# A change to a kernel

A Trainium2 kernel in raw Bass. Each change is traced through the code before it is run; then its result is given, and at the end why.

## The inputs

From the reference program:

~~~python
D_MODEL = 1024
BATCH = 1
SEQ = 512
DEPTH = 1
MIX_WIDTH = D_MODEL
MOBA_WIDTH = MIX_WIDTH // 2
MOBA_HEAD_DIM = 64
MOBA_HEADS = MOBA_WIDTH // MOBA_HEAD_DIM
MOBA_BLOCK = 256
MOBA_TOPK = 3
QUERY_CHUNK = 128
GDN_WIDTH = MIX_WIDTH - MOBA_WIDTH
GDN_HEAD_DIM = 128
GDN_HEADS = GDN_WIDTH // GDN_HEAD_DIM
GDN_CONV = 4
GDN_CHUNK = 64
IN_SPLITS = (MOBA_WIDTH,) * 4 + (GDN_WIDTH,) * 4 + (GDN_HEADS, GDN_HEADS)
IN_WIDTH = sum(IN_SPLITS)
RMS_EPS = 1e-6
NEG_INF = -1e30
A_HEADS = 4
A_DK = 128
A_DV = 128
A_CHUNK = 64
A_QK_W = A_HEADS * A_DK
A_V_W = A_HEADS * A_DV
B_HEADS = 8
B_KV_GROUPS = 2
B_HPG = B_HEADS // B_KV_GROUPS
B_HEAD_DIM = 64
B_Q_W = B_HEADS * B_HEAD_DIM
B_KV_W = B_KV_GROUPS * B_HEAD_DIM
CMP_LEN = 32
CMP_STRIDE = 16
CMP_HIDDEN = 256
SEL_LEN = 64
SEL_TOPK = 16
WINDOW = 512
Q_BLOCK = 128
FORCE_SCORE = 1e4
NEG = -1e30
ROPE_THETA = 500000.0
ROT_DIM = B_HEAD_DIM // 4
D_FF = 4 * D_MODEL
EPS = 1e-6
N_IN = int(sum(IN_SIZES))
def setup_inputs(seed=0):
    out = dict(first_inputs(seed))
    for name, value in second_inputs(seed + 1).items():
        if name != "x":
            out[name + "_2"] = value
    return out
def setup_inputs(seed=0):
    import zlib
    import numpy as np
    out = dict(_drawn_inputs(seed))
    spreads = {}
    factors = {'norm1_g_2': 5.4,
     'lb_param_2': 2.814,
     'hgrn_norm_g_2': 8.0,
     'cmp_pe_k_2': 8.0,
     'cmp_pe_v_2': 38.128,
     'cmp_w1_k_2': 2.87,
     'cmp_w2_k_2': 2.875,
     'norm2_g_2': 14.184,
     'final_g_2': 7.791}
    for name, (base, spread) in spreads.items():
        noise = np.random.default_rng([zlib.crc32(name.encode()), seed]).standard_normal(out[name].shape)
        drawn = base * np.exp(spread * noise) if base else spread * noise
        out[name] = __import__('jax').numpy.asarray(drawn.astype(out[name].dtype))
    for name, factor in factors.items():
        out[name] = (out[name] * factor).astype(out[name].dtype)
    return out
~~~

## The kernel

This version passes the check below. Parts that the changes do not touch are left out, as marked.

~~~python
from contextlib import ExitStack
import numpy as np
import concourse.bass as bass
from concourse import mybir
F32 = mybir.dt.float32
F32R = mybir.dt.float32r
I32 = mybir.dt.int32
ALU = mybir.AluOpType
ACT = mybir.ActivationFunctionType
AX = mybir.AxisListType.X
P = 128
T = 512
NT = T // P
D = 1024
KD = D // P
NC = 512
EPS = 1e-6
# ... lines 18 to 25 left out
UPS = 4
D1_SLABS = 3
Q1_SLABS = 4
O1_SLABS = 2
# ... lines 30 to 32 left out
BR_UNITS = 8
# ... lines 34 to 36 left out
U_DZ = U_D1 + UPS * D1_SLABS
U_Q1 = U_DZ + UPS
U_O1 = U_Q1 + UPS * Q1_SLABS
U_B2 = U_O1 + UPS * O1_SLABS
U_AI = U_B2 + UPS * B2_SLABS
U_Q2 = U_AI + UPS
U_GATE = U_Q2 + UPS * Q2_SLABS
U_BR = U_GATE + UPS * GATE_SLABS
U_O2 = U_BR + BR_UNITS
U_FF = U_O2 + UPS * O2_SLABS
SLAB_D1 = 1
SLAB_DZ = SLAB_D1 + D1_SLABS
SLAB_Q1 = SLAB_DZ + 1
SLAB_O1 = SLAB_Q1 + Q1_SLABS
SLAB_B2 = SLAB_O1 + O1_SLABS
SLAB_AI = SLAB_B2 + B2_SLABS
SLAB_Q2 = SLAB_AI + 1
SLAB_GATE = SLAB_Q2 + Q2_SLABS
# ... lines 55 to 58 left out
U_HALF = UPS * FF1_SLABS + 2 * FF2_UNITS
N_UNITS = U_FF + FF_HALVES * U_HALF
SLAB_END = SLAB_FF + FF_HALVES * SLABS_HALF
RING = 4
# ... lines 63 to 113 left out
def two_blocks(nc, units, consts, params, x, w_ba, norm_post, final_g, positions, pe_kv, w1_kv, w2_kv, out):
# ... lines 115 to 119 left out
    with ctx:
# ... lines 121 to 125 left out
        SMALL = sb("small", [P, 384], F32, 14.5)
# ... lines 127 to 129 left out
        X = sb("residual", [P, NT, D], F32, 48)
        ht_hi = sb("ht_hi", [P, KD, T], F32R, 64)
        ht_lo = sb("ht_lo", [P, KD, T], F32R, 80)
        def const(name):
            a, b = CONST_COLS[name]
            return C[:, a:b]
        def param(name, k=0, n=1):
            a = PARAM_COLS[name][0] + k
            return PAR[:, a:a + n]
        ident = const("ident")
# ... lines 140 to 142 left out
        xn = sb("normalized", [P, NT, D], F32, 160)
# ... lines 144 to 148 left out
        diag = sb("rstd_diagonal", [P, T], F32, 204)
# ... lines 150 to 163 left out
        mixed = sb("mixed", [P, NT, D], F32, 96)
        post_w = sb("norm_post_sb", [P, D], F32, 196)
        acc = [nc.alloc_psum_tensor(f"acc{b}", [P, NC], F32) for b in range(4)]
        aux = [nc.alloc_psum_tensor(f"aux{b}", [P, NC], F32) for b in range(4)]
        consts_in, ident_in, params_in = sem("consts_in"), sem("ident_in"), sem("params_in")
        diag_ready, row_summed, row_ready = sem("diag_ready"), sem("row_summed"), sem("row_ready")
# ... lines 170 to 172 left out
        raw_in = [sem(f"raw_in{j}") for j in range(RING)]
# ... lines 174 to 177 left out
        acc_out = [sem(f"acc_out{b}") for b in range(4)]
        dve = sem("dve_step")
        flipped = sem("flipped")
        flip_hi = sem("flip_hi")
        flip_lo = sem("flip_lo")
# ... lines 183 to 199 left out
        def alone(eng):
            eng.sem_inc(wait_passed, 1)
# ... lines 202 to 206 left out
        def weight_piece(pe, unit, j, b, k0, hi, lo, slab, first, last, tokens_out):
# ... lines 208 to 210 left out
            if first:
                pe.wait_ge(acc_out[b], slab)
            for kk in range(2):
                k = k0 + kk
                cols = slice(b * P, (b + 1) * P)
# ... lines 216 to 233 left out
        def slab_in_pieces(pe, unit, hi, lo, slab, tokens_out, units=UPS):
            at = [0]
            def fill(n):
                for p in range(at[0], min(at[0] + n, 4 * units)):
                    j, b = divmod(p, 4)
                    weight_piece(pe, unit + j, j, b, 2 * j, hi, lo, slab, j == 0, j == units - 1, tokens_out)
                at[0] += n
            return fill
# ... lines 242 to 246 left out
        def flip_chunk(pe, source, k, n):
            if n >= 4:
                pe.wait_ge(flip_lo, n - 3)
                pe.wait_ge(flip_hi, n - 3)
            for t in range(NT):
                done = nc.tensor.transpose(aux[k % 4][:, t * P:(t + 1) * P], source(t, k), ident)
            done.then_inc(flipped, 1)
# ... lines 254 to 256 left out
        def residual_chunk(t, k):
            return X[:, t, k * P:(k + 1) * P]
        def weight_unit(pe, unit, j, hi, lo, slab, tokens_out, count):
            pe.wait_ge(flip_lo, count + 2 * j + 2)
            for b in range(4):
                weight_piece(pe, unit + j, j, b, 2 * j, hi, lo, slab, j == 0, j == UPS - 1, tokens_out)
        def opening_slab(pe, unit, slab, tokens_out, count, chunk_ready, rows):
            for k in range(4):
                chunk_ready(k)
                flip_chunk(pe, residual_chunk, k, count + k)
            pe.wait_ge(flip_lo, count + 2)
            fill = slab_in_pieces(pe, unit, ht_hi, ht_lo, slab, tokens_out)
            for k in range(4, KD):
                fill(1)
                chunk_ready(k)
                flip_chunk(pe, residual_chunk, k, count + k)
            weight_unit(pe, unit, 1, ht_hi, ht_lo, slab, tokens_out, count)
            weight_unit(pe, unit, 2, ht_hi, ht_lo, slab, tokens_out, count)
            pe.wait_ge(flip_lo, count + KD)
            pe.wait_ge(consts_in, 16)
            pe.wait_ge(diag_ready, rows + 1)
            nc.tensor.matmul(aux[0][:], const("ones"), diag[:], start=True, stop=True).then_inc(row_summed, 1)
            weight_unit(pe, unit, 3, ht_hi, ht_lo, slab, tokens_out, count)
        def flip_hi_part(act, hi, chunks, count, weight, first=0):
            for k in range(first, chunks):
                act.wait_ge(flipped, count + k + 1)
                nc.scalar.activation(hi[:, k], aux[k % 4][:], ACT.Copy, scale=weight(k)).then_inc(flip_hi, 1)
        def flip_lo_chunk(eng, hi, lo, k, count, weight):
            eng.wait_ge(flip_hi, count + k + 1)
            nc.vector.scalar_tensor_tensor(out=lo[:, k], in0=aux[k % 4][:], scalar=weight(k),
                                           in1=hi[:, k].bitcast(F32), op0=ALU.mult,
                                           op1=ALU.subtract).then_inc(flip_lo, 1)
        def flip_lo_part(eng, hi, lo, chunks, count, weight):
            for k in range(chunks):
                flip_lo_chunk(eng, hi, lo, k, count, weight)
        FLIP1, FLIP_MIXED = 0, KD
        FLIP2 = FLIP_MIXED + KD
        FLIP_A, FLIP_B = FLIP2 + KD, FLIP2 + KD + 4
        FLIP3 = FLIP_B + 4
        def rsqrt(step, v, y, t):
            step(nc.vector.tensor_scalar(y.bitcast(I32), v.bitcast(I32), -0.5, float(0x5f3759df),
# ... lines 298 to 304 left out
        def rstd_diagonal(step):
            for t in range(NT):
                done = nc.vector.tensor_scalar(diag[:, t * P:(t + 1) * P], ident, rstd[:, t:t + 1], None, ALU.mult)
                if t < NT - 1:
                    step(done)
            done.then_inc(diag_ready, 1)
        def rstd_row(eng, rows):
            eng.wait_ge(row_summed, rows + 1)
            nc.vector.tensor_copy(R[:], aux[0][:]).then_inc(row_ready, 1)
            eng.wait_ge(row_ready, rows + 1)
        def small(a, n):
            return SMALL[:, a:a + n]
        ff_scale = small(348, 4)
        ss, rstd, tmp4 = small(0, 4), small(4, 4), small(8, 4)
# ... lines 319 to 325 stand in the diff
        scored = sem("scored")
        biased = sem("biased")
        probs = sem("probs_ready")
        probs_flipped = sem("probs_flipped")
# ... lines 330 to 339 left out
        def attention_on_tensor(pe, first, steps, B, score, values, fill):
            def scores(n):
# ... lines 342 to 349 left out
                score(n, B.scores[n % B.ring][:, :w], slice(t * P, (t + 1) * P), w).then_inc(scored, 1)
            def flip(n):
# ... lines 352 to 354 left out
                for j in range(n % NT + 1):
                    done = nc.tensor.transpose(B.flips[n % len(B.flips)][:, j * P:(j + 1) * P],
                                               B.pr[:, n % B.ring, j * P:(j + 1) * P], ident)
# ... lines 358 to 377 left out
        def attention_on_scalar(act, first, steps, B, beside):
# ... lines 379 to 383 left out
            for n in range(steps + B.lag):
                if n < steps:
# ... lines 386 to 389 left out
                    nc.scalar.activation(B.pr[:, n % B.ring, :w], B.pr[:, n % B.ring, :w], ACT.Exp,
                                         scale=-1.0, bias=nmin[:, m:m + 1],
# ... lines 392 to 395 left out
        def attention_on_vector(eng, first, steps, B, step, stage, parts, opened, bias, gate, result, beside):
# ... lines 397 to 402 left out
            def negate(n):
# ... lines 404 to 408 left out
                nc.vector.tensor_tensor_reduce(
                    out=B.pr[:, n % B.ring, :w], in0=B.scores[n % B.ring][:, :w], in1=bias(n)[:, T - w:],
                    scale=1.0, scalar=3.0e38, op0=ALU.add, op1=ALU.min,
# ... lines 412 to 442 left out
        on = {n: sem(n) for n in names}
# ... lines 444 to 460 left out
        HB = {n: sb(f"hgrn_{n}", [P, T], F32, 160 + 2 * i) for i, n in enumerate(hn)}
# ... lines 462 to 493 left out
        fin_w = sb("final_sb", [P, D], F32, 192)
        sq4 = sb("half_squares", [P, NC], F32, 196)
        last_y = [small(352 + t, 1) for t in range(NT)]
# ... lines 497 to 521 left out
        def hgrn_head_on_tensor(pe, h, fill):
            KD, KT, QL, KL = (HB[f"{n}{h % 2}"] for n in ("KD", "KT", "QL", "KL"))
# ... lines 524 to 529 left out
            for t in range(NT):
                done = nc.tensor.transpose(aux[0][:, t * P:(t + 1) * P], KL[:, t * P:(t + 1) * P], ident)
# ... lines 532 to 534 left out
            for t in range(NT):
                a, m, z = t * P, t * P + CHUNKS, (t + 1) * P
                qd = PB2[:, h]
                nc.tensor.matmul(aux[1][0:CHUNKS, a:m], KD[:, a:m], qd[:, a:m], start=True, stop=True)
                nc.tensor.matmul(aux[1][0:CHUNKS, m:z], KT[:, a:m], qd[:, m:z], start=True, stop=True)
                done = nc.tensor.matmul(aux[1][CHUNKS:P, m:z], KD[:, m:z], qd[:, m:z], start=True, stop=True)
            done.then_inc(on["h_attn"], 1)
            fill(3)
# ... lines 543 to 549 left out
            fill(3)
# ... lines 551 to 558 left out
                    done = nc.tensor.matmul(o, QL[:, t * P:(t + 1) * P], HB["SS"][:, (t - 1) * P:t * P],
                                            start=False, stop=True)
            done.then_inc(on["h_o"], 1)
            if h >= 2:
                for k in range(3):
# ... lines 564 to 571 stand in the diff
                pe.wait_ge(acc_out[b], SLAB_Q2)
            for h in range(HG):
                hgrn_head_on_tensor(pe, h, slab_in_pieces(pe, h * UPS + U_Q2, ht_hi, ht_lo, h + SLAB_Q2, h >= 2))
            fill = slab_in_pieces(pe, U_GATE, ht_hi, ht_lo, SLAB_GATE, False)
            fill(1)
            pe.wait_ge(on["rot_used"], N_ROPED)
            rotate(pe, aux[0], ROPED[-1])
            fill(10)
            for kv in range(2):
# ... lines 581 to 593 left out
                if kv == 0:
                    fill(4)
# ... lines 596 to 598 left out
                    fill(1)
                    pe.wait_ge(flip_lo, FLIP_A + 2)
            pe.wait_ge(flip_lo, FLIP_A + 4)
# ... lines 602 to 605 left out
            gates = [slab_in_pieces(pe, U_GATE + UPS * n, ht_hi, ht_lo, SLAB_GATE + n, False)
# ... lines 607 to 661 left out
            fill = slab_in_pieces(pe, U_O2 + UPS, mt_hi, mt_lo, SLAB_O2 + 1, True)
            fill(6)
            for k in range(4):
                for t in range(NT):
                    if k == 0:
                        pe.wait_ge(acc_out[t], SLAB_O2 + 1)
# ... lines 668 to 670 left out
            for k in range(4, KD):
                for t in range(NT):
                    if k == 4:
                        pe.wait_ge(acc_out[t], SLAB_O2 + 2)
# ... lines 675 to 679 left out
            for f in range(FF_HALVES):
                if f:
                    with pe.Fori(0, FF1_SLABS) as i:
                        weight_slab(pe, i * UPS + (f * U_HALF + U_FF), ht_hi, ht_lo, i + (f * SLABS_HALF + SLAB_FF), False)
                with pe.Fori(0, FF_HALVES - f) as n:
                    weight_slab(pe, n * FF2_UNITS + (f * U_HALF + U_FF + UPS * FF1_SLABS), ff_hi, ff_lo,
                                n + (f * SLABS_HALF + SLAB_FF + FF1_SLABS), True, units=FF2_UNITS,
                                operand=(on["fflo_s"], f * 16 + 1))
            slab, unit, paired = SLAB_END - 1, N_UNITS - FF2_UNITS, FF2_UNITS - 2
# ... lines 689 to 694 left out
        def hgrn_exps_on_scalar(act, h):
# ... lines 696 to 701 left out
            nc.scalar.activation(HB[f"KD{h % 2}"][:], HB["B"][:], ACT.Exp, scale=-1.0).then_inc(on["h_exps"], 1)
# ... lines 703 to 713 left out
            nc.scalar.activation(HB["SQ"][:], aux[3][:], ACT.Square).then_inc(on["h_oa"], 1)
        def act_second(act):
            act.dma_start(pos[:], positions).then_inc(pos_in, 16)
            flip_hi_part(act, ht_hi, 4, FLIP2, lambda k: param("norm1", k))
            act.wait_ge(on["post_done"], 12)
# ... lines 719 to 725 stand in the diff
                act.wait_ge(acc_out[b], SLAB_AI)
            nc.scalar.activation(PB2[:, 4:8], PB2[:, 4:8], ACT.Tanh, scale=0.5).then_inc(on["h_th"], 1)
            act.wait_ge(on["h_th"], 1)
            act.wait_ge(on["lb_done"], 1)
            for h in range(HG):
                nc.scalar.activation(LF[:, h], PB2[:, 4 + h], ACT.Ln, scale=c1[:, h:h + 1],
                                     bias=c2[:, h:h + 1]).then_inc(on["h_lf"], 1)
            hgrn_exps_on_scalar(act, 0)
            hgrn_exps_on_scalar(act, 1)
            for b in range(4):
                wait_bank(act, b, SLAB_AI, U_AI + UPS - 1)
                nc.scalar.activation(VH[:, b], acc[b][:], ACT.Copy, scale=rstd[:, b:b + 1]).then_inc(acc_out[b], 1)
# ... lines 738 to 744 left out
            for h in range(HG):
# ... lines 746 to 748 left out
                for b in range(4):
                    wait_bank(act, b, h + SLAB_Q2, h * UPS + (U_Q2 + UPS - 1))
                    if h >= 2:
                        nc.scalar.activation(PA2[:, h - 1, b], acc[b][:], ACT.Copy,
                                             scale=rstd[:, b:b + 1]).then_inc(acc_out[b], 1)
                    else:
                        nc.scalar.activation(PB2[:, h * 4 + (8 + b)], acc[b][:], ACT.Copy).then_inc(acc_out[b], 1)
# ... lines 756 to 760 left out
            for b in range(4):
                act.wait_ge(acc_out[b], SLAB_GATE)
# ... lines 763 to 801 left out
            def gates_tanh(n, gate, at):
                for b in range(4):
                    act.wait_ge(acc_out[b], SLAB_GATE + n + 1)
                nc.scalar.activation(gate[:, at:at + 4], gate[:, at:at + 4], ACT.Tanh,
                                     scale=0.5).then_inc(on["gate_tanh"], 1)
# ... lines 807 to 812 left out
            flip_hi_part(act, yb_hi, 4, FLIP_B, lambda k: 1.0)
            with act.Fori(0, 2) as s:
                for b in range(4):
                    act.wait_ge(on["m_merged"], s * 4 + (b + 1))
                    nc.scalar.activation(mt_hi[:, s * 4 + b], gate_b[:, s * 4 + b], ACT.Copy, scale=0.5)\
                        .then_inc(on["mt_hi_s"], 1)
            flip_hi_part(act, ht_hi, KD, FLIP3, lambda k: param("norm2", k))
            for t in range(NT):
                act.wait_ge(acc_out[t], SLAB_FF)
                nc.scalar.activation(xn[:, t], X[:, t], ACT.Square,
                                     accum_out=ss[:, t:t + 1]).then_inc(on["x3_squares"], 1)
            with act.Fori(0, FF_HALVES) as f:
                with act.Fori(0, FF1_SLABS) as i:
                    for b in range(4):
                        act.wait_ge(on["fflo_s"], f * 16 + i * 4 + 1)
                        wait_bank(act, b, f * SLABS_HALF + i + SLAB_FF, f * U_HALF + i * UPS + (U_FF + UPS - 1))
                        nc.scalar.activation(ff_r[:, b], acc[b][:], ACT.Relu).then_inc(acc_out[b], 1)
                    for b in range(4):
# ... lines 831 to 848 stand in the diff
            V = nc.vector
            def mean_root(squares):
                eng.wait_ge(squares, NT)
                step(V.tensor_scalar(ss, ss, 1.0 / D, EPS, ALU.mult, ALU.add))
                rsqrt(step, ss, rstd, tmp4)
            def rotary_tables():
# ... lines 855 to 857 left out
                step(V.tensor_scalar(ang, turns, const("inv_freq"), None, ALU.mult))
                for s, quarter in ((0, 0.25), (1, 0.0)):
                    red = rope[:, s]
                    step(V.tensor_scalar(turns, ang, float(1 / (2 * np.pi)), quarter, ALU.mult, ALU.add))
# ... lines 862 to 864 left out
                    for part in TWO_PI_PARTS[1:]:
                        step(V.scalar_tensor_tensor(out=red, in0=turns, scalar=-float(part), in1=red,
                                                    op0=ALU.mult, op1=ALU.add))
                    if s == 0:
                        step(V.tensor_scalar(red, red, float(np.pi / 2), None, ALU.add))
                    done = V.tensor_scalar(red, red, 3.1415925, -3.1415925, ALU.min, ALU.max)
# ... lines 871 to 882 stand in the diff
                    wait_bank(eng, b, i + SLAB_B2, i * UPS + (U_B2 + UPS - 1))
                    V.tensor_tensor(PB2[:, i * 4 + b], acc[b][:], R[:], ALU.mult).then_inc(acc_out[b], 1)
            feature_slab_out(0)
            V.tensor_tensor(c1, param("lb", 0, 4), param("lb", 4, 4), ALU.subtract).then_inc(on["lb_in"], 1)
# ... lines 887 to 893 left out
            for b in range(4):
                eng.wait_ge(acc_out[b], SLAB_AI)
# ... lines 896 to 907 left out
            def hgrn_gates_on_vector(h):
                B, E, KD, KT, QL, KL = HB["B"], HB["E"], *(HB[f"{n}{h % 2}"] for n in ("KD", "KT", "QL", "KL"))
# ... lines 910 to 940 left out
            def hgrn_head_on_vector(h):
# ... lines 942 to 962 left out
                V.tensor_reduce(heads(h_ss)[:, :, one], HB["SQ"][:].rearrange("p (t d) -> p t d", t=NT),
                                AX, ALU.add).then_inc(on["h_summed"], 1)
            hgrn_gates_on_vector(0)
            hgrn_gates_on_vector(1)
            for h in range(HG):
# ... lines 968 to 974 left out
                if h == 2:
                    for b in range(4):
                        eng.wait_ge(acc_out[b], SLAB_Q2 + 2)
# ... lines 978 to 1012 left out
            def scale_gate(n, b, gate, at):
                wait_bank(eng, b, SLAB_GATE + n, U_GATE + UPS * n + UPS - 1)
                V.tensor_tensor(gate[:, at + b], acc[b][:], R[:], ALU.mult).then_inc(acc_out[b], 1)
# ... lines 1016 to 1076 left out
            def branch_a_out(s, b):
# ... lines 1078 to 1081 left out
                V.scalar_tensor_tensor(out=chunk, in0=chunk, scalar=1.0, in1=acc[b][:], op0=ALU.add,
                                       op1=ALU.mult).then_inc(acc_out[b], 1)
# ... lines 1084 to 1109 left out
            with eng.Fori(0, 2) as s:
                for b in range(4):
                    both = gate_b[:, s * 4 + b]
                    wait_bank(eng, b, s + (SLAB_BR + 2), s * 2 + (U_BR + 5))
                    V.scalar_tensor_tensor(out=TM[:, b % 2], in0=both, scalar=1.0, in1=acc[b][:], op0=ALU.add,
                                           op1=ALU.mult).then_inc(acc_out[b], 1)
                    eng.wait_ge(acc_out[b], s + (SLAB_BR + 3))
# ... lines 1117 to 1120 left out
            def add_to_residual(slab, last_unit, n, scale=None):
                for b in range(4):
                    wait_bank(eng, b, slab, last_unit)
                    cols = X[:, b, n * NC:(n + 1) * NC] if isinstance(n, int) else X[:, b, bass.ts(n, NC)]
                    if scale is None:
                        V.tensor_tensor(cols, cols, acc[b][:], ALU.add).then_inc(acc_out[b], 1)
                    else:
                        V.scalar_tensor_tensor(out=cols, in0=acc[b][:], scalar=scale[:, b:b + 1], in1=cols,
                                               op0=ALU.mult, op1=ALU.add).then_inc(acc_out[b], 1)
            for i in range(O2_SLABS):
                add_to_residual(i + SLAB_O2, i * UPS + (U_O2 + UPS - 1), i)
                for k in range(4 * i, 4 * i + 4):
                    flip_lo_chunk(eng, ht_hi, ht_lo, k, FLIP3, lambda k: param("norm2", k))
            mean_root(on["x3_squares"])
            step(V.tensor_tensor(ff_scale, rstd, rstd, ALU.mult))
            for f in range(FF_HALVES):
                with eng.Fori(0, FF1_SLABS) as i:
                    for b in range(4):
                        eng.wait_ge(acc_out[b], f * SLABS_HALF + i + (SLAB_FF + 1))
                        V.tensor_tensor(ff_s[:, b], ff_r[:, b], ff_r[:, b], ALU.mult).then_inc(on["square_s"], 1)
                    for b in range(4):
                        eng.wait_ge(on["ffhi_s"], f * 16 + i * 4 + (b + 1))
                        V.tensor_tensor(ff_lo[:, i * 4 + b], ff_s[:, b], ff_hi[:, i * 4 + b].bitcast(F32),
                                        ALU.subtract).then_inc(on["fflo_s"], 1)
                with eng.Fori(0, FF_HALVES - f) as n:
# ... lines 1146 to 1154 stand in the diff
            new = slice(NC, D)
            def add_half(t):
# ... lines 1157 to 1187 stand in the diff
        @block.sync
        def _(sp):
            rows = x.rearrange("(t p) d -> p t d", p=P)
            def columns_in(q):
                cols = slice(q * 2 * P, (q + 1) * 2 * P)
                sp.dma_start(X[:, :, cols], rows[:, :, cols]).then_inc(x_in[q], 16)
            def unit_in(j):
                sp.dma_start(raw[:, j].rearrange("p k n -> p (k n)"), units[j]).then_inc(raw_in[j], 16)
# ... lines 1196 to 1201 left out
            sp.wait_ge(x_in[2], 16)
            unit_in(2)
            sp.wait_ge(x_in[3], 16)
            sp.dma_start(C[:, P:], consts[:, P:]).then_inc(consts_in, 16)
            unit_in(3)
            sp.dma_start(wba[:].rearrange("p k n -> p (k n)"), w_ba).then_inc(small_in, 16)
            keys_first = U_O1 // RING + 1
            def units_in(first, last):
                with sp.Fori(first, last) as i:
                    for j in range(RING):
                        sp.wait_ge(w_split, i * RING + (j - RING + 1))
                        sp.dma_start(raw[:, j].rearrange("p k n -> p (k n)"),
                                     units[i * RING + j]).then_inc(raw_in[j], 16)
            units_in(1, keys_first)
            for pair in range(4):
                sp.wait_ge(on["k_split_1"], pair + 1)
                turned = others_turned if pair else first_turned
                sp.dma_start(kt1[0:DH, pair].bitcast(F32), ks1[DH:P, pair].bitcast(F32)).then_inc(turned, 16)
                sp.dma_start(kt1[DH:P, pair].bitcast(F32), ks1[0:DH, pair].bitcast(F32)).then_inc(turned, 16)
            units_in(keys_first, N_UNITS // RING)
            sp_rest(sp)
        @block.gpsimd
        def _(pool):
            def split(unit, i, j, reused, pieces):
# ... lines 1226 to 1232 left out
                if pieces == 1:
                    done = nc.gpsimd.tensor_tensor(w_lo[:, slot], raw[:, j], w_hi[:, slot].bitcast(F32), ALU.subtract)
                else:
                    for kk in range(2):
                        for first in (0, NC // 2):
                            cols = slice(first, first + NC // 2)
# ... lines 1239 to 1244 stand in the diff
                    pool.wait_ge(biased, MOBA + NT * (head + 1))
                    nc.gpsimd.tensor_scalar(bias[:], bias[:], 0.25, None, ALU.mult).then_inc(alibi_scaled, 1)
                    t = head - 2
                    if t >= 0:
                        if t == 0:
                            pool.wait_ge(on["go_rs_ready"], 1)
                        nc.gpsimd.tensor_tensor(GO[:, t], GO[:, t], spread(go_rs[:, t * HG:(t + 1) * HG], DG),
                                                ALU.mult).then_inc(on["go_scaled"], 1)
                        pool.wait_ge(on["go_scaled"], t + 1)
                        nc.gpsimd.tensor_tensor(DZ[:, t], DZ[:, t], GO[:, t].rearrange("p h d -> p (h d)"),
# ... lines 1255 to 1265 stand in the diff
                for h in range(HG):
                    done = nc.tensor.matmul(bank[:, h * P:(h + 1) * P], left(h), right(h), start=start, stop=stop)
                return done
            pe.wait_ge(on["tg_ready"], n + 1)
            nc.tensor.matmul(aux[0][:], const("ones"), G["TG"][:], start=True, stop=True)
            nc.tensor.matmul(aux[1][:], const("ones"), G["IB"][:], start=True, stop=True).then_inc(on["row_sums"], 1)
            fill(1)
# ... lines 1273 to 1276 left out
            fill(5)
            pe.wait_ge(on["u0"], n + 1)
            for h in range(HG):
                done = nc.tensor.transpose(aux[0][:, h * P:(h + 1) * P], G["U"][:, h], ident)
            done.then_inc(on["t0"], 1)
            fill(1)
            pe.wait_ge(on["t0_out"], n + 1)
            for m in range(6):
# ... lines 1285 to 1289 left out
                fill(1)
# ... lines 1291 to 1298 left out
            fill(1)
# ... lines 1300 to 1315 left out
        def _(pe):
            for count in (*acc_ready, scored):
                pe.sem_inc(count, 1)
# ... lines 1319 to 1329 left out
            fill = slab_in_pieces(pe, U_DZ, ht_hi, ht_lo, SLAB_DZ, True)
# ... lines 1331 to 1347 left out
            nc.tensor.matmul(aux[2][:, 16:32], const("ones"), gcol, start=True,
                             stop=True).then_inc(on["gate_cols"], 1)
            fill(2)
            pe.wait_ge(on["gate_done"], 1)
            for by_token in (False, True):
                with pe.Fori(2 * by_token, 2 * by_token + 2) as n:
                    fill = slab_in_pieces(pe, n * UPS + U_Q1, ht_hi, ht_lo, n + SLAB_Q1, by_token)
                    delta_tile_on_tensor(pe, n, fill)
            for b in range(4):
                pe.wait_ge(acc_out[b], SLAB_O1)
# ... lines 1358 to 1374 left out
        def delta_tile_on_scalar(act, n):
# ... lines 1376 to 1385 left out
            nc.scalar.activation(G["WN"][:], aux[0][:], ACT.Copy, scale=-1.0).then_inc(on["wn_out"], 1)
# ... lines 1387 to 1389 left out
        def _(act):
            for count in (*acc_out, on["conv_silu"]):
                act.sem_inc(count, 1)
# ... lines 1393 to 1398 left out
            for t in range(NT):
                nc.scalar.activation(xn[:, t], X[:, t], ACT.Square,
                                     accum_out=ss[:, t:t + 1]).then_inc(on["x_squares"], 1)
# ... lines 1402 to 1411 left out
            nc.scalar.activation(heads(beta), bv[:, :, 0:4], ACT.Tanh, scale=0.5).then_inc(on["ba_tanh"], 1)
            nc.scalar.activation(nega, param("a_log", 0, HG), ACT.Exp).then_inc(on["ba_tanh"], 1)
            nc.scalar.activation(t32[:, 0:16], t32[:, 0:16], ACT.Exp, scale=-1.0).then_inc(on["ba_exps"], 1)
            act.wait_ge(on["ba_exps"], 1)
            nc.scalar.activation(t32[:, 16:32], t32[:, 0:16], ACT.Ln, bias=1.0).then_inc(on["sp_log"], 1)
# ... lines 1417 to 1427 left out
            for b in range(4):
                wait_bank(act, b, SLAB_DZ, U_DZ + UPS - 1)
                nc.scalar.activation(DZ[:, b], acc[b][:], ACT.Silu, scale=rstd[:, b:b + 1]).then_inc(acc_out[b], 1)
# ... lines 1431 to 1435 left out
            def tile_on_scalar(n, by_token):
                delta_tile_on_scalar(act, n)
                for b in range(4):
                    wait_bank(act, b, n + SLAB_Q1, n * UPS + (U_Q1 + UPS - 1))
                    if by_token:
                        nc.scalar.activation(PA[:, n + -2, b], acc[b][:], ACT.Copy,
                                             scale=rstd[:, b:b + 1]).then_inc(acc_out[b], 1)
                    else:
                        nc.scalar.activation(PB[:, n * 4 + (12 + b)], acc[b][:], ACT.Copy).then_inc(acc_out[b], 1)
# ... lines 1445 to 1452 left out
            for b in range(4):
                act.wait_ge(acc_out[b], SLAB_O1)
            nc.scalar.activation(Z1, Z1, ACT.Silu).then_inc(on["z_silu"], 1)
            nc.scalar.activation(small(364, 1), rstd[:, 0:1], ACT.Exp, scale=0.0)
            squares_of_tile(NT - 1)
            act.wait_ge(on["o_out"], NT + 1)
# ... lines 1459 to 1470 stand in the diff
            step = Steps(eng, dve)
            for count in (values_used, on["g_reduced"], on["o_out"], on["rot_used"], on["h_summed"],
                          on["mt_lo_s"], on["fflo_s"]):
                eng.sem_inc(count, 1)
            V = nc.vector
            def row_norm(squares, n, width):
                step(V.tensor_scalar(ss, ss, 1.0 / width, EPS, ALU.mult, ALU.add))
                rsqrt(step, ss, rstd, tmp4)
            eng.wait_ge(params_in, 16)
            for k in range(4):
                flip_lo_chunk(eng, ht_hi, ht_lo, k, FLIP1, lambda k: param("norm_pre", k))
            eng.wait_ge(on["x_squares"], NT)
            row_norm(ss, NT, D)
            eng.wait_ge(ident_in, 16)
            rstd_diagonal(step)
            for k in range(4, KD):
                flip_lo_chunk(eng, ht_hi, ht_lo, k, FLIP1, lambda k: param("norm_pre", k))
# ... lines 1488 to 1496 left out
            for i in step.loop(3, 12):
                for b in range(4):
                    wait_bank(eng, b, i + SLAB_D1, i * UPS + (U_D1 + UPS - 1))
                    V.tensor_tensor(PB[:, i * 4 + b], acc[b][:], R[:], ALU.mult).then_inc(acc_out[b], 1)
                for b in range(4):
                    eng.wait_ge(acc_out[b], i + (SLAB_D1 + 1))
# ... lines 1503 to 1537 left out
            for n in range(8):
                eng.wait_ge(on["g_copy"] if n < 4 else on["g_square"], n + 1 if n < 4 else n - 3)
                V.tensor_reduce(sums[:, n // 4, :, n % 4], sq[:], AX, ALU.add).then_inc(on["g_reduced"], 1)
# ... lines 1541 to 1556 left out
            def delta_tile_on_vector(n, beside, after_solved, last):
# ... lines 1558 to 1570 left out
                V.tensor_tensor(G["U"][:], each_head(ident), G["MA0"][:], ALU.subtract).then_inc(on["u0"], 1)
# ... lines 1572 to 1632 left out
            for b in range(4):
                eng.wait_ge(acc_out[b], SLAB_Q1 + 2)
            def open_attention(n):
# ... lines 1636 to 1641 left out
                step(V.tensor_copy(alibi[0][:], const("alibi")))
                step(V.tensor_scalar(alibi[1][:], const("alibi"), 0.5, None, ALU.mult))
# ... lines 1644 to 1649 left out
            def beside(n):
                if n == 2:
                    squares_summed(NT - 1, slice((NT - 1) * HG, NT * HG))
                if n == 3:
                    eng.wait_ge(on["z_silu"], 1)
                if n == 5:
                    step(V.tensor_scalar(go_ss, go_ss, 1.0 / DG, EPS, ALU.mult, ALU.add))
                    rsqrt(step, go_ss, go_rs, t32[:, 0:16])
                    eng.sem_inc(on["go_rs_ready"], 1)
            attention_on_vector(eng, MOBA, STEPS, moba_banks, step, moba_stage, 5, 5, moba_bias, None,
# ... lines 1660 to 1683 stand in the diff
    import concourse.bacc as bacc
    from concourse.bass_utils import run_bass_kernel_spmd
    a = {k: np.asarray(v) for k, v in inputs.items()}
    w, w2 = a["w_in"][0], a["w_in_2"][0]
    q2 = w2[:, 2048:2560].reshape(D, 2, 4, DH).transpose(0, 2, 1, 3).reshape(D, NC)
    kv = w2[:, 2560:3328]
    gate = w2[:, 3352:5400]
    at = lambda m, *starts: [m[:, c:c + NC] for c in starts]
    slabs = at(w, 2048, 2560, 3072, 3584, 0, 512, 1024, 1536)
    slabs += at(a["w_out"][0], 0, NC)
# ... lines 1694 to 1697 left out
    slabs += at(gate, 0, NC, D, D + NC)
    slabs += at(a["w_br_a_2"][0], 0, NC) + at(a["w_br_b_2"][0], 0, NC)
    slabs += [a["w_out_2"][0][:, n:n + NC] for n in (0, NC)]
    for f in range(FF_HALVES):
        half = slice(f * FF // 2, (f + 1) * FF // 2)
        slabs += [a["w_ff1_2"][0][:, half][:, i * NC:(i + 1) * NC] for i in range(FF1_SLABS)]
        slabs += [a["w_ff2_2"][0][half, n:n + NC] for n in (0, NC)]
# ... lines 1705 to 1709 left out
    put("norm1", by_partition(a["norm1_g_2"][0]))
# ... lines 1711 to 1741 left out
~~~

## The check

Each version is built for the chip and then run in the instruction-level simulator with its race detector on. The run must end, and the outputs must be finite and agree with the reference within bounds. A version can fail by a data race, a semaphore race, a deadlock, NaN or inf, wrong values, a read of memory that it has not written, or a refusal by the build. The simulator fills memory that was never written with NaN and refuses most reads of bytes that still belong to an earlier tile.

## Change 1, to the kernel above

~~~diff
--- before.py
+++ after.py
@@ -319,7 +319,7 @@
         beta, gcol, ba, rkq, ssq = small(16, 16), small(32, 16), small(48, 32), small(80, 32), small(112, 32)
         eg, egl, dl, c_bk = small(144, 16), small(160, 16), small(176, 16), small(192, 16)
         c_kbg, c_kdec, c_rq = small(208, 16), small(224, 16), small(240, 16)
-        half_ss = small(340, 8)
+        half_ss, eps_col, deviation = small(340, 8), small(365, 1), small(366, 4)
         go_ss, go_rs, t32, nega = small(272, 16), small(288, 16), small(304, 32), small(336, 4)
         nmin, psum_, rs8 = small(0, 16), small(48, 16), small(80, 16)
         q_staged = sem("q_staged")
@@ -564,8 +564,36 @@
                     rotate(pe, aux[k], ROPED[3 * (h - 2) + k])
             fill(6)
         def pe_second(pe):
-            opening_slab(pe, U_B2, SLAB_B2, False, FLIP2,
-                         lambda k: pe.wait_ge(on["post_done"], (4, 8, 12, 12)[k // 2]), 1)
+            pe.wait_ge(flip_hi, FLIP2 - 2)
+            pe.wait_ge(flip_lo, FLIP2 - 2)
+            for t in range(NT):
+                pe.wait_ge(on["post_done"], t + 1)
+                for k in range(2):
+                    done = nc.tensor.transpose(aux[k][:, t * P:(t + 1) * P], residual_chunk(t, k), ident)
+                    if t == NT - 1:
+                        done.then_inc(flipped, 1)
+            fill = slab_in_pieces(pe, U_B2, ht_hi, ht_lo, SLAB_B2, False)
+            pe.wait_ge(flip_lo, FLIP2 + 2)
+            fill(2)
+            pe.wait_ge(on["post_done"], 2 * NT)
+            flip_chunk(pe, residual_chunk, 2, FLIP2 + 2)
+            flip_chunk(pe, residual_chunk, 3, FLIP2 + 3)
+            fill(2)
+            pe.wait_ge(on["post_done"], 3 * NT)
+            flip_chunk(pe, residual_chunk, 4, FLIP2 + 4)
+            flip_chunk(pe, residual_chunk, 5, FLIP2 + 5)
+            pe.wait_ge(flip_lo, FLIP2 + 4)
+            for k in (6, 7):
+                fill(1)
+                flip_chunk(pe, residual_chunk, k, FLIP2 + k)
+            fill(2)
+            pe.wait_ge(flip_lo, FLIP2 + 6)
+            fill(4)
+            pe.wait_ge(flip_lo, FLIP2 + 8)
+            fill(1)
+            pe.wait_ge(diag_ready, 2)
+            nc.tensor.matmul(aux[0][:], const("ones"), diag[:], start=True, stop=True).then_inc(row_summed, 1)
+            fill(3)
             weight_slab(pe, U_B2 + UPS, ht_hi, ht_lo, SLAB_B2 + 1, False)
             weight_slab(pe, U_AI, ht_hi, ht_lo, SLAB_AI, True)
             for b in range(4):
@@ -719,7 +747,14 @@
             for t in range(NT):
                 nc.scalar.activation(xn[:, t], X[:, t], ACT.Square,
                                      accum_out=ss[:, t:t + 1]).then_inc(on["x2_squares"], 1)
-            flip_hi_part(act, ht_hi, KD, FLIP2, lambda k: param("norm1", k), first=4)
+                if t == 1:
+                    flip_hi_part(act, ht_hi, 6, FLIP2, lambda k: param("norm1", k), first=4)
+                if t == 2:
+                    flip_hi_part(act, ht_hi, 7, FLIP2, lambda k: param("norm1", k), first=6)
+            flip_hi_part(act, ht_hi, KD, FLIP2, lambda k: param("norm1", k), first=7)
+            act.wait_ge(on["x2_squares"], NT)
+            nc.scalar.activation(deviation, ss, ACT.Sqrt, scale=1.0 / D,
+                                 bias=eps_col).then_inc(on["x2_squares"], 1)
             act.wait_ge(on["lb_in"], 1)
             nc.scalar.activation(c1, c1, ACT.Tanh, scale=0.5).then_inc(on["lb_tanh"], 1)
             for b in range(4):
@@ -831,18 +866,24 @@
                         act.wait_ge(on["square_s"], f * 16 + i * 4 + (b + 1))
                         nc.scalar.activation(ff_hi[:, i * 4 + b], ff_s[:, b], ACT.Copy).then_inc(on["ffhi_s"], 1)
             act.dma_start(fin_w[:], final_g).then_inc(fin_in, 16)
+            nc.scalar.activation(small(364, 1), rstd[:, 0:1], ACT.Sqrt, scale=0.0)
             def squares_of_half(n, t):
                 act.wait_ge(acc_out[t], SLAB_END - 1 + n)
                 nc.scalar.activation(sq4[:], X[:, t, n * NC:(n + 1) * NC], ACT.Square,
                                      accum_out=half_ss[:, 4 * n + t:4 * n + t + 1]).then_inc(on["x4_squares"], 1)
-                act.wait_ge(on["x4_squares"], n * NT + t + 1)
-            for t in range(NT):
-                squares_of_half(0, t)
-            for t in range(NT):
-                squares_of_half(1, t)
+                act.wait_ge(on["x4_squares"], n * (NT + t) + t + 1)
+            def first_half_scaled(t):
                 act.wait_ge(on["last_scale"], t + 1)
                 nc.scalar.activation(xn[:, t, 0:NC], xn[:, t, 0:NC], ACT.Copy,
                                      scale=last_y[t]).then_inc(on["final_s"], 1)
+            for t in range(NT):
+                squares_of_half(0, t)
+            for t in range(NT):
+                squares_of_half(1, t)
+                nc.scalar.activation(deviation[:, t:t + 1], half_ss[:, 4 + t:5 + t], ACT.Sqrt, scale=1.0 / D,
+                                     bias=half_ss[:, t:t + 1]).then_inc(on["x4_squares"], 1)
+                if t:
+                    first_half_scaled(t - 1)
         TWO_PI_PARTS = (6.28125, 2029.0 / 2 ** 20, 2 * np.pi - 6.28125 - 2029.0 / 2 ** 20)
         ROUND = 1.5 * 2 ** 23
         def dve_second(eng, step):
@@ -871,12 +912,11 @@
                     if s == 0:
                         step(done)
                 done.then_inc(on["trig_in"], 1)
-            for k in range(2, 4):
+            for k in range(2, KD):
                 flip_lo_chunk(eng, ht_hi, ht_lo, k, FLIP2, lambda k: param("norm1", k))
-            mean_root(on["x2_squares"])
+            eng.wait_ge(on["x2_squares"], NT + 1)
+            step(V.reciprocal(rstd, deviation))
             rstd_diagonal(step)
-            for k in range(4, KD):
-                flip_lo_chunk(eng, ht_hi, ht_lo, k, FLIP2, lambda k: param("norm1", k))
             rstd_row(eng, 1)
             def feature_slab_out(i):
                 for b in range(4):
@@ -1146,9 +1186,8 @@
                     add_to_residual(f * SLABS_HALF + n + (SLAB_FF + FF1_SLABS),
                                     f * U_HALF + n * FF2_UNITS + (U_FF + UPS * FF1_SLABS + FF2_UNITS - 1), n, ff_scale)
             eng.wait_ge(fin_in, 16)
-            step(V.tensor_scalar(fin_w[:], fin_w[:], -1.0 / 8192, None, ALU.mult))
             eng.wait_ge(on["x4_squares"], NT)
-            step(V.tensor_scalar(half_ss[:, 0:4], half_ss[:, 0:4], D * EPS, None, ALU.add))
+            step(V.tensor_scalar(half_ss[:, 0:4], half_ss[:, 0:4], 1.0 / D, EPS, ALU.mult, ALU.add))
             for t in range(NT):
                 eng.wait_ge(acc_out[t], SLAB_END - 1)
                 step(V.tensor_tensor(xn[:, t, 0:NC], X[:, t, 0:NC], fin_w[:, 0:NC], ALU.mult))
@@ -1157,31 +1196,27 @@
                 wait_bank(eng, t, SLAB_END - 1, N_UNITS - 1)
                 V.scalar_tensor_tensor(out=X[:, t, new], in0=acc[t][:], scalar=ff_scale[:, t:t + 1], in1=X[:, t, new],
                                        op0=ALU.mult, op1=ALU.add).then_inc(acc_out[t], 1)
-            def root(t):
-                v, h, y = ss[:, t:t + 1], tmp4[:, t:t + 1], last_y[t]
-                eng.wait_ge(on["x4_squares"], NT + t + 1)
-                step(V.tensor_scalar(v, half_ss[:, t:t + 1], half_ss[:, 4 + t:5 + t], 1.0 / D, ALU.add, ALU.mult))
-                step(V.tensor_scalar(y.bitcast(I32), v.bitcast(I32), -0.5, float(0x5f3759df),
-                                     ALU.mult, ALU.add))
-                for three in (3.0, 12.0, 768.0):
-                    step(V.scalar_tensor_tensor(out=h, in0=v, scalar=y, in1=y, op0=ALU.mult, op1=ALU.mult))
-                    done = V.scalar_tensor_tensor(out=y, in0=h, scalar=-three, in1=y, op0=ALU.add, op1=ALU.mult)
-                    if three < 768.0:
-                        step(done)
-                done.then_inc(on["last_scale"], 1)
-            add_half(0)
-            for t in range(NT):
-                root(t)
-                if t < NT - 1:
-                    add_half(t + 1)
+            def scaled(t):
+                eng.wait_ge(on["x4_squares"], NT + 2 * t + 2)
+                V.reciprocal(last_y[t], deviation[:, t:t + 1]).then_inc(on["last_scale"], 1)
                 eng.wait_ge(on["last_scale"], t + 1)
                 V.scalar_tensor_tensor(out=xn[:, t, new], in0=X[:, t, new], scalar=last_y[t], in1=fin_w[:, new],
                                        op0=ALU.mult, op1=ALU.mult).then_inc(on["final_n"], 1)
+            for t in range(NT):
+                add_half(t)
+                if t:
+                    scaled(t - 1)
+            scaled(NT - 1)
+            V.tensor_scalar(xn[:, NT - 1, 0:NC], xn[:, NT - 1, 0:NC], last_y[NT - 1], None,
+                            ALU.mult).then_inc(on["final_n"], 1)
         def sp_rest(sp):
             rows = out.rearrange("(t p) d -> p t d", p=P)
             for t in range(NT):
-                sp.wait_ge(on["final_s"], t + 1)
-                sp.wait_ge(on["final_n"], t + 1)
+                if t < NT - 1:
+                    sp.wait_ge(on["final_s"], t + 1)
+                    sp.wait_ge(on["final_n"], t + 1)
+                else:
+                    sp.wait_ge(on["final_n"], NT + 1)
                 sp.dma_start(rows[:, t], xn[:, t]).then_inc(stored, 16)
             sp.wait_ge(stored, 16 * NT)
         block = ctx.enter_context(nc.Block())
@@ -1239,6 +1274,8 @@
                             done = nc.gpsimd.tensor_tensor(w_lo[:, slot, kk, cols], raw[:, j, kk, cols],
                                                            w_hi[:, slot, kk, cols].bitcast(F32), ALU.subtract)
                 done.then_inc(w_split, 1)
+            def after_mid_norm():
+                pool.wait_ge(on["post_done"], NT)
             def beside_attention():
                 for head in range(H1 - 2):
                     bias = alibi[head % 2]
@@ -1255,11 +1292,14 @@
                                                 ALU.mult).then_inc(on["go_done"], 1)
             for j in range(RING):
                 split(j, 0, j, j >= PARTS, 1)
-            for first, last, pieces in ((UPS, U_O1, 4), (U_O1, U_O1 + RING, 4), (U_O1 + RING, U_O2, 4), (U_O2, N_UNITS, 1)):
+            for first, last, pieces in ((UPS, U_O1, 4), (U_O1, U_O1 + RING, 4), (U_O1 + RING, U_B2, 4), (U_B2, U_B2 + RING, 4),
+                                          (U_B2 + RING, U_O2, 4), (U_O2, N_UNITS, 1)):
                 with pool.Fori(first // RING, last // RING) as i:
                     for j in range(RING):
                         if first == U_O1 and j == PARTS:
                             beside_attention()
+                        if first == U_B2 and j == 1:
+                            after_mid_norm()
                         split(i * RING + j, i, j, True, pieces)
         def delta_tile_on_tensor(pe, n, fill):
             def per_head(bank, left, right, start=True, stop=True):
@@ -1459,12 +1499,18 @@
             act.dma_start(post_w[:], norm_post).then_inc(post_in, 16)
             attention_on_scalar(act, MOBA, STEPS, moba_banks, lambda n: None)
             flip_hi_part(act, ht_hi, KD, FLIP_MIXED, lambda k: param("gdn_norm") if k >= 4 else 1.0)
+            nc.scalar.activation(small(364, 1), rstd[:, 0:1], ACT.Sqrt, scale=0.0)
             for n in range(O1_SLABS):
                 for b in range(4):
                     wait_bank(act, b, n + SLAB_O1, n * UPS + (U_O1 + UPS - 1))
                     nc.scalar.activation(xn[:, b, n * NC:(n + 1) * NC], acc[b][:], ACT.Square,
                                          accum_out=half_ss[:, 4 * n + b:4 * n + b + 1])\
                         .then_inc(on["mixed_squares"], 1)
+                    if n:
+                        act.wait_ge(acc_out[3], SLAB_O1 + 1)
+                        act.wait_ge(on["mixed_squares"], 4 + 2 * b + 1)
+                        nc.scalar.activation(deviation[:, b:b + 1], half_ss[:, 4 + b:5 + b], ACT.Sqrt, scale=1.0 / D,
+                                             bias=half_ss[:, b:b + 1]).then_inc(on["mixed_squares"], 1)
             act_second(act)
         @block.vector
         def _(eng):
@@ -1660,24 +1706,28 @@
                                 lambda n: Z1[:, n % NT, n // NT * DH:(n // NT + 1) * DH], beside)
             flip_lo_part(eng, ht_hi, ht_lo, KD, FLIP_MIXED, lambda k: param("gdn_norm") if k >= 4 else 1.0)
             eng.wait_ge(post_in, 16)
-            for n in range(O1_SLABS):
-                cols = slice(n * NC, (n + 1) * NC)
-                for b in range(4):
-                    eng.wait_ge(on["mixed_squares"], 4 * n + b + 1)
-                    V.tensor_tensor(mixed[:, b, cols], acc[b][:], post_w[:, cols], ALU.mult)\
-                        .then_inc(acc_out[b], 1)
-            step(V.tensor_reduce(ss, half_ss.rearrange("p (n t) -> p t n", n=2), AX, ALU.add))
-            row_norm(ss, NT, D)
-            for first, last in ((0, 256), (256, 512), (512, 1024)):
+            step(V.memset(eps_col, EPS))
+            for b in range(4):
+                eng.wait_ge(on["mixed_squares"], b + 1)
+                if b == 3:
+                    step(V.tensor_scalar(half_ss[:, 0:4], half_ss[:, 0:4], 1.0 / D, EPS, ALU.mult, ALU.add))
+                V.tensor_tensor(mixed[:, b, 0:NC], acc[b][:], post_w[:, 0:NC], ALU.mult).then_inc(acc_out[b], 1)
+            def residual_part(t, first, last):
+                V.scalar_tensor_tensor(out=X[:, t, first:last], in0=mixed[:, t, first:last], scalar=rstd[:, t:t + 1],
+                                       in1=X[:, t, first:last], op0=ALU.mult,
+                                       op1=ALU.add).then_inc(on["post_done"], 1)
+            for t in range(NT):
+                eng.wait_ge(on["mixed_squares"], 4 + 2 * t + 1)
+                step(V.tensor_tensor(mixed[:, t, NC:], acc[t][:], post_w[:, NC:], ALU.mult))
+                eng.wait_ge(on["mixed_squares"], 4 + 2 * t + 2)
+                V.reciprocal(rstd[:, t:t + 1], deviation[:, t:t + 1]).then_inc(acc_out[t], 1)
+                eng.wait_ge(acc_out[t], SLAB_B2)
+                residual_part(t, 0, 256)
+            for k in range(2):
+                flip_lo_chunk(eng, ht_hi, ht_lo, k, FLIP2, lambda k: param("norm1", k))
+            for first, last in ((256, 512), (512, 1024)):
                 for t in range(NT):
-                    if first == 0:
-                        eng.wait_ge(acc_out[t], SLAB_B2)
-                    V.scalar_tensor_tensor(out=X[:, t, first:last], in0=mixed[:, t, first:last], scalar=rstd[:, t:t + 1],
-                                           in1=X[:, t, first:last], op0=ALU.mult,
-                                           op1=ALU.add).then_inc(on["post_done"], 1)
-                if first == 256:
-                    for k in range(2):
-                        flip_lo_chunk(eng, ht_hi, ht_lo, k, FLIP2, lambda k: param("norm1", k))
+                    residual_part(t, first, last)
             eng.wait_ge(on["post_done"], 12)
             dve_second(eng, step)
 def kernel(**inputs):
~~~

### Trace

1. Hunks in order.
   - SMALL gains `eps_col` (column 365) and `deviation` (366..369), beside `half_ss` (340..347).
   - `pe_second` replaces `opening_slab` with hand-ordered transposes and fills (aux0..3, `flipped`, `flip_lo`, `post_done`).
   - `act_second` interleaves the `ss` squares with flips 4..7 and adds a Sqrt into `deviation` with a fifth `x2_squares`.
   - The ACT tail has a dummy Sqrt on column 364, a Sqrt per token tile on `x4_squares`, and `first_half_scaled` for tiles 0..2 only.
   - `dve_second` runs flips 2..7 and then a reciprocal.
   - The DVE tail scales `half_ss` by 1/D plus EPS, drops the -1/8192 factor, and uses `scaled(t)`.
   - SP waits `final_n` 5 for the last tile.
   - Pool splits its unit loops at U_B2 and waits `post_done` 4.
   - The ACT O1 evacuation adds Sqrt with `mixed_squares`.
   - The DVE O1 evacuation is reordered, with `acc_out` raised by a reciprocal.

2. SMALL columns. 369 lies inside 384. The visible neighbours are `ff_scale` 348..351, `last_y` 352..355 and the dummy at 364. Some small() names (c1, c2, `h_ss`) are in left-out lines, so an overlap with those cannot be tested. Each new column is written before use: `eps_col` by `step(V.memset(eps_col, EPS))`, `deviation` by ACT's Sqrt.

3. O1 counts on `mixed_squares`. ACT n=0 gives 1..4. At n=1, bank b's Square gives 4+2b+1 and its Sqrt 4+2b+2: 5,6 for b=0, 9,10 for b=2, 11,12 for b=3. DVE waits b+1, then 4+2t+1 and 4+2t+2, so these match. All increments come from ACT, so no foreign increment can meet a wait.

4. Does Sqrt read `half_ss[:, b]` before the 1/D and EPS scaling? DVE does the scaling under `step` at b == 3, before the tensor_tensor that raises `acc_out[3]` to SLAB_O1+1. ACT's `act.wait_ge(acc_out[3], SLAB_O1 + 1)` therefore follows it. DVE scales only after `mixed_squares` 4, when all four columns exist. The radicand is second/D + first/D + EPS, as intended. `half_ss[:, 4+b]` is read after ACT's wait on its own Square.

5. Can that wait close a cycle? ACT is then past Square(n=1, b=0). DVE's release of bank 3 needs only `mixed_squares` 4, already given. PE's next slab needs `acc_out[b]` = SLAB_O1+1, which DVE gives bank by bank. No cycle.

6. Bank release to B2. The reciprocal raises `acc_out[t]` to SLAB_O1+2 = SLAB_B2 (O1_SLABS = 2). The DVE read of `acc[t]` is in the preceding `step(...)`, and ACT's Square on it finished before `mixed_squares` 4+2t+1. PE cannot write the bank under either reader. The ACT and DVE reads of one bank are separated by the same wait, so there is no collision.

7. DVE read-after-write. The Trainium skill's Vector engine page says the drain does not make a same-engine read-after-write safe. `residual_part(t, 0, 256)` reads `rstd[:, t]` and part of the first half of `mixed`. `eng.wait_ge(acc_out[t], SLAB_B2)` waits on the reciprocal itself, and bank t's earlier `mixed` write made the preceding increment on that semaphore. The second half of `mixed` is stepped. ACT's dummy read of `rstd[:, 0:1]` precedes the Squares in a strict-FIFO queue, whose Sqrt count the DVE awaits before writing `rstd`.

8. `pe_second`, first two chunks. FLIP2 = 16. Chunks 16 and 17 use aux0 and aux1, last held by chunks 12 and 13, which need `flip_lo` 14. The code waits `FLIP2 - 2` = 14 on both semaphores. At t=0 `post_done` is 1, meaning X[:,0,0:256] is ready, exactly chunks 0 and 1. At t=3 each transpose raises `flipped`, to 17 and 18.

9. Remaining chunks. Chunks 2,3 (256..511) wait `post_done` 8; chunks 4..7 wait 12. `flip_chunk(4)` waits 17 on both flip counts, chunk 5 waits 18, chunk 6 19, chunk 7 20, so each reused bank is drained.
   Fills are 2+2+1+1+2+4+1+3 = 16 pieces. Pieces 0..3 (chunks 0,1) follow `flip_lo` 18; 4..7 follow 20; 8..11 follow 22; 12..15 follow 24. The row-sum matmul uses aux0 after 24, and chunk 4 was its last content. `diag_ready` 2 equals the old rows+1. The dropped `consts_in` wait was already met by PE in the first opening slab, where `opening_slab` waits `consts_in` 16.

10. Is there a cycle among the three engines here? ACT flips 0..3, waits `post_done` 12, squares 0 and 1, flips 4,5, squares 2, flips 6, squares 3, flips 7, then Sqrt. DVE flips 0,1, finishes `post_done` 12, flips 2..7, and only then waits `x2_squares` 5. PE's flip of chunk 6 needs `flip_lo` 20, i.e. DVE's chunks 2,3, whose hi parts ACT made before waiting on `post_done`. ACT flip 4 needs `flipped` 21, for which PE needs `flip_lo` 18. The order is consistent. DVE writes the diagonal after flip 7, and PE then sums.

11. `x2_squares`: four squares, then ACT waits NT before the Sqrt over `ss`, giving 5. `eps_col` was stepped before `post_done`, on which ACT waited. Overwriting `deviation` follows DVE's older reads through `post_done` 12. Overwriting ht_hi follows the O1 matmuls, which complete in order on PE before `flipped` rises.

12. Pool. U_B2 differs from U_O1 by 8, and the region sizes shown are multiples of 4 (U_D1 itself is left out). The new ranges join end to end. The wait on `post_done` 4 sits before unit U_B2+1. DVE reaches 4 using only units below U_B2, all split by then; PE's transposes of chunks 0 to 5 precede its use of U_B2+1. No cycle.

13. The tail. `x4_squares`: n=0 gives 1..4; n=1 gives 5,6 / 7,8 / 9,10 / 11,12. ACT's own wait is `n * (NT + t) + t + 1`: for n=1, t=0 gives 5, t=2 gives 9, t=3 gives 11. Correct. DVE waits NT+2t+2 = 6, 8, 10, 12.
   The bias `half_ss[:, t]` is scaled under `step` before `add_half(0)`; ACT's square for tile t waits `acc_out[t]` = SLAB_END, raised by `add_half(t)`.
   The extra dummy reads `rstd` after the `square_s` waits, which follow the last `mean_root`.

14. Interlock of the tail. ACT at t=1 needs `add_half(1)`, issued before `scaled(0)`; then `first_half_scaled(0)` needs `last_scale` 1, given by `scaled(0)` from count 6. For t=3, `first_half_scaled(2)` needs `scaled(2)`, issued after `add_half(3)`. Then `scaled(3)` needs 12, given by ACT before its last scaling. It drains.
   DVE's read of X's new half follows its own write through ACT's `acc_out[t]` wait.

15. Stores. `final_s` reaches 3 and `final_n` 4, then 5 from DVE's tile-3 first half. That reads a stepped `xn` and awaited `last_y[3]`. SP waits `final_n` 5 for tile 3, covering both halves. The result is X·fin_w/deviation; the removed -1/8192 belonged to the removed constants 3, 12, 768: their rounds scale the root by a fixed negative factor, so both must go together, and both do.

16. Values and legality. Sqrt takes per-partition bias pointers on ScalarE, which the engine allows. The Trainium skill's ScalarE page measures sqrt at 58 ULP at most, a few 1e-6 relative, applied per row.

17. Weighing. No wait count, bank handover or ordering was found broken. The riskiest new access is Sqrt's bias read of `half_ss[:, b]` beside DVE's in-place scaling; `act.wait_ge(acc_out[3], SLAB_O1 + 1)` closes it. What remains is the unseen SMALL layout and numeric margin. The forecast is a pass.

Verdict before the run: it passes the check (chance of passing: 86 in 100).

### Result

The version passed the check. It also gave the right result on a Trainium2 chip.

## Why change 1 passed

A near version failed with a semaphore race:

~~~text
SemaphoreRace: DVE (I-10061) increments semaphore 239:final_s from 3 to 4 and is not ordered after SP (I-278)'s wait for it >= 3, which can be met by Activation (I-7319) (incremented it to 3) and also by this update: on hardware the wait may pass after either.
~~~

From that version to this one:

~~~diff
--- before.py
+++ after.py
@@ -1208,11 +1208,14 @@
                     scaled(t - 1)
             scaled(NT - 1)
-            step(V.tensor_scalar(xn[:, NT - 1, 0:NC], xn[:, NT - 1, 0:NC], last_y[NT - 1], None, ALU.mult))
-            eng.sem_inc(on["final_s"], 1)
+            V.tensor_scalar(xn[:, NT - 1, 0:NC], xn[:, NT - 1, 0:NC], last_y[NT - 1], None,
+                            ALU.mult).then_inc(on["final_n"], 1)
         def sp_rest(sp):
             rows = out.rearrange("(t p) d -> p t d", p=P)
             for t in range(NT):
-                sp.wait_ge(on["final_s"], t + 1)
-                sp.wait_ge(on["final_n"], t + 1)
+                if t < NT - 1:
+                    sp.wait_ge(on["final_s"], t + 1)
+                    sp.wait_ge(on["final_n"], t + 1)
+                else:
+                    sp.wait_ge(on["final_n"], NT + 1)
                 sp.dma_start(rows[:, t], xn[:, t]).then_inc(stored, 16)
             sp.wait_ge(stored, 16 * NT)
~~~

The weak point is the last handover to the output DMA. Tiles 0 to 2 have their first half scaled on ACT, which raises `final_s`. Tile 3 is scaled on DVE.

In the near version DVE also raised `final_s`, through `eng.sem_inc(on["final_s"], 1)`. SP's tile-2 wait is `final_s` >= 3. ACT issues `first_half_scaled(2)` only after the Sqrt that takes `x4_squares` to 12. That count is all DVE needs from ACT for `scaled(NT - 1)` and its last multiply. DVE's increment could therefore arrive while ACT's third was pending, and SP could store tile 2 with an unscaled first half. The message names this pair: DVE I-10061, and SP I-278's wait, which Activation I-7319 should meet. The harm on a chip is not run.

In the passing version `final_s` is raised only by ACT, to 3. Tile 3 signals through `.then_inc(on["final_n"], 1)`, and SP waits `sp.wait_ge(on["final_n"], NT + 1)`. Every `final_n` increment is DVE's: four from `scaled`, then the fifth, so value n names one instruction.

The deciding rule is the one behind the message: an increment that could also satisfy a wait must be ordered after that wait, or after the increments that the wait counts.

The trace in hindsight. The forecast was right. Step 15 comes closest: it counts `final_s` to 3 and `final_n` to 5. It never asks whether a second engine raises either semaphore, the test step 3 applied to `mixed_squares`, so the near version's hazard is not named. Step 17 ranks the `half_ss` bias read as riskiest; that wait is sound, and the passing run includes it, but no shown run leaves it out. Step 2 rested on left-out SMALL names, step 9 on an unprinted first call of `opening_slab`, and step 12 on an unprinted `U_D1`. Step 16's 58 ULP was measured only over [1,2). The pass settles the numeric doubt for these inputs, and the chip gave the right result too.

To carry over. When the last tile's work moves to another engine, list who increments each semaphore the consumer waits on, and check that the new engine's increment cannot stand in for a pending one from the old engine.
